# A change to a kernel

A Trainium2 kernel in raw Bass. Each change is traced through the code before it is run; then its result is given, and at the end why.

## The inputs

From the reference program:

~~~python
D_MODEL = 1024
BATCH = 1
SEQ = 256
DEPTH = 2
N_EVEN = (DEPTH + 1) // 2
N_ODD = DEPTH // 2
EPS = 1e-6
LRU_WIDTH = D_MODEL // 2
LRU_BLOCKS = 8
LRU_BLOCK = LRU_WIDTH // LRU_BLOCKS
CONV_W = 4
LRU_C = 8.0
FOX_HEADS = 8
FOX_HEAD_DIM = (D_MODEL // 2) // FOX_HEADS
FOX_WIDTH = FOX_HEADS * FOX_HEAD_DIM
Q_BLOCK = 128
EVEN_SPLITS = [LRU_WIDTH, 2 * LRU_WIDTH, 2 * LRU_WIDTH + FOX_WIDTH, 2 * LRU_WIDTH + 2 * FOX_WIDTH, 2 * LRU_WIDTH + 3 * FOX_WIDTH]
EVEN_IN = 2 * LRU_WIDTH + 3 * FOX_WIDTH + FOX_HEADS
GLA_HEADS = 4
GLA_DK = (D_MODEL // 2) // GLA_HEADS
GLA_DV = D_MODEL // GLA_HEADS
GLA_RANK = 16
GLA_TAU = 16.0
GLA_CHUNK = 64
GLA_KW = GLA_HEADS * GLA_DK
GLA_VW = GLA_HEADS * GLA_DV
ODD_SPLITS = [GLA_KW, 2 * GLA_KW, 2 * GLA_KW + GLA_VW, 2 * GLA_KW + 2 * GLA_VW]
ODD_IN = 2 * GLA_KW + 2 * GLA_VW + GLA_RANK
D_FF = 2816
N_EXPERTS = 8
TOP_K = 2
D_FF_EXPERT = 3584
N_MIXERS = 4
GROUP_W = D_MODEL // N_MIXERS
HEAD_DIM = 64
FFN_RESID = 0.5
SC_WIDTH = 3
def setup_inputs(seed=0):
    out = dict(first_inputs(seed))
    for name, value in second_inputs(seed + 1).items():
        if name != "x":
            out[name + "_2"] = value
    return out
def setup_inputs(seed=0):
    import zlib
    import numpy as np
    out = dict(_drawn_inputs(seed))
    spreads = {}
    factors = {'ev_ga_b': 8.0,
     'ev_gx_b': 8.0,
     'ev_f_b': 84.68,
     'od_gate_b': 8.159,
     'rk_k_a_2': 32.498,
     'od_head_norm': 2.757}
    for name, (base, spread) in spreads.items():
        noise = np.random.default_rng([zlib.crc32(name.encode()), seed]).standard_normal(out[name].shape)
        drawn = base * np.exp(spread * noise) if base else spread * noise
        out[name] = __import__('jax').numpy.asarray(drawn.astype(out[name].dtype))
    for name, factor in factors.items():
        out[name] = (out[name] * factor).astype(out[name].dtype)
    return out
~~~

## The kernel

This version passes the check below. Parts that the changes do not touch are left out, as marked.

~~~python
import math
from contextlib import ExitStack
import concourse.bass as bass
from concourse import mybir
F32 = mybir.dt.float32
F32R = mybir.dt.float32r
ALU = mybir.AluOpType
ACT = mybir.ActivationFunctionType
AX = mybir.AxisListType
P = 128
S = 256
TT = S // P
D = 1024
KT = D // P
F_DENSE = 2816 // P
NE = 8
GW = 512
GROUPS = 3584 // GW
RING = 6
LEAD = 3
EPS = 1e-6
# ... lines 22 to 25 left out
ARENA_W = 19696
EV_COLS = [("col", P)] * 16 + [("row", 512), ("row", 8)]
OD_COLS = [("col", P)] * 8 + [("row", 512)] * 4 + [("row", 16)]
HY_COLS = [("col", P)] * 8 + [("row", 256)] + [("col", P)] * 11
def units(cols):
    x, k = 0, 0
    for kind, n in cols:
        kn = KT if n <= P else 1024 // n
        yield kind == "row", n, [(k + i, x, i * kn, kn) for i in range(KT // kn)]
        x, k = x + n, k + KT // kn
def build(nc, A, out):
    ctx = ExitStack()
    with ctx:
        ctx.enter_context(nc.allow_non_contiguous_dma(reason="small parameter rows"))
        def sb(name, shape, dt=F32):
            return ctx.enter_context(nc.sbuf_tensor(name, shape, dt))
# ... lines 42 to 48 stand in the diff
                ph["units"] = list(units(kw["cols"]))
                at["c"] += sum(len(pieces) for _, _, pieces in ph["units"])
# ... lines 51 to 62 stand in the diff
        EV_OUT = phase("out", w=A["ev_w_out"][0])
        EV_FFN = phase("ffn", tiles=F_DENSE, w1=A["ev_ffn_w1"], w3=A["ev_ffn_w3"], w2=A["ev_ffn_w2"])
        OD_PROJ = phase("proj", w=A["od_w_in"][0], cols=OD_COLS)
        OD_OUT = phase("out", w=A["od_w_out"][0])
        MOE = phase("moe", groups=NE * GROUPS, w1=A["od_exp_w1"][0], w3=A["od_exp_w3"][0], w2=A["od_exp_w2"][0])
        HY = []
        for l in range(2):
            f1 = phase("ffn", tiles=F_DENSE, w1=A["ffn1_w_gate_2"][l:l + 1],
                       w3=A["ffn1_w_up_2"][l:l + 1], w2=A["ffn1_w_down_2"][l:l + 1])
            pr = phase("proj", w=A["w_in_2"][l], cols=HY_COLS)
            ou = phase("out", w=A["w_out_2"][l])
            f2 = phase("ffn", tiles=F_DENSE, w1=A["ffn2_w_gate_2"][l:l + 1],
# ... lines 75 to 78 left out
        for ph in plan:
# ... lines 80 to 87 left out
        XLO = sb("xlo", [P, KT, S], F32R)
        H = sb("h", [P, TT, D])
        HID = sb("hid", [P, 2, S])
        HIDHI = sb("hidhi", [P, 2, S], F32R)
        HIDLO = sb("hidlo", [P, 2, S], F32R)
        SIL = sb("sil", [P, 2, S])
        IDENT = sb("ident", [P, P])
# ... lines 95 to 106 left out
        GBC = sb("gbc", [P, 2, D])
        STAT = sb("stat", [P, 84])
        ARENA_AT = -(-nc.sbuf_base // 32) * 32
        ARENA = sb("arena", [P, ARENA_W])
        HN = ARENA[:, ARENA_W - 2 * D:].rearrange("p (t d) -> p t d", t=TT)
        class Carve:
            def __init__(self):
                self.at = 0
            def __call__(self, *dims, dt=F32, parts=P):
# ... lines 116 to 118 left out
                ap = ARENA[0:parts, self.at:self.at + n]
                self.at += n
                assert self.at <= ARENA_W - 2 * D, self.at
                if len(dims) == 2:
                    ap = ap.rearrange("p (a b) -> p a b", a=dims[0])
# ... lines 124 to 133 stand in the diff
        conv_ready gates_mm sig_ready aexp_ready gelu_ready root_in root_ready spx_ready spe_ready lrk_act small_ready cum_ready cumev_ready
        score_ready logit_ready prob_ready probn_ready probt_ready probt_copied pv_ready
# ... lines 136 to 170 left out
        for l in range(2):
            for n, src in (("sc_conv_w", None), ("rk_mu", None), ("rk_w0", None), ("rk_a0", None), ("rk_k_k", None),
# ... lines 173 to 179 left out
                else:
# ... lines 181 to 187 stand in the diff
            tile, r = row_at[name]
# ... lines 189 to 195 left out
        EV_KEEP = c.at
# ... lines 197 to 206 left out
        AMX, ASUM, AREC = c(16), c(16), c(16)
# ... lines 208 to 239 left out
        HNH = XHI[:, :, :].rearrange("p a b -> p (a b)").rearrange("p (t d) -> p t d", t=TT)
        HNL = XLO[:, :, :].rearrange("p a b -> p (a b)").rearrange("p (t d) -> p t d", t=TT)
        SILG, HIDG, HIDGHI, HIDGLO = (x[:, :, :].rearrange("p a b -> p (a b)") for x in (SIL, HID, HIDHI, HIDLO))
        c.at = over[0] = MOE_OVER
# ... lines 244 to 272 left out
        c.at = HY_EARLY
# ... lines 274 to 276 left out
        c.at = HY_DEC
# ... lines 278 to 281 left out
            def link(ins):
                n[0] += 1
                ins.then_inc(s[name], 1)
                eng.wait_ge(s[name], n[0])
# ... lines 286 to 290 left out
        def _(sp):
# ... lines 292 to 304 left out
            for ph in plan:
# ... lines 306 to 313 left out
                elif ph["kind"] == "moe":
                    for G in range(N_GROUPS + 1):
                        e, g = divmod(G, GROUPS)
                        if G < N_GROUPS:
                            for a, w in enumerate((ph["w1"], ph["w3"])):
                                for j in range(4):
                                    c_ = m_chunk(G, 4 * a + j)
                                    src = w[e][2 * j * P:(2 * j + 2) * P, g * GW:(g + 1) * GW]
# ... lines 322 to 345 left out
            sp.wait_ge(s["h_ready"], 2 * 11)
            sp.dma_start(out[0].rearrange("(t p) d -> p t d", p=P), H[:, :, :]).then_inc(s["out_done"], 16)
# ... lines 348 to 353 left out
        def _(pool):
            link = order(pool, "pool_order")
# ... lines 356 to 361 stand in the diff
            pool.wait_ge(s["ident_ready"], 1)
            link(nc.gpsimd.memset(ROWS[:, :, :], 0.0))
            for dst, src in row_loads:
                pool.dma_start(dst, src).then_inc(s["loads_done"], 16)
            link(nc.gpsimd.memset(GA[:, :, :], 0.0))
            link(nc.gpsimd.memset(GX[:, :, :], 0.0))
            for dst, src in ((GA, A["ev_ga_w"]), (GX, A["ev_gx_w"])):
                for n in range(8):
                    o = 64 * (n % 2)
                    pool.dma_start(dst[o:o + 64, n // 2, o:o + 64], src[0, n]).then_inc(s["loads_done"], 16)
# ... lines 372 to 387 left out
            for lv in range(6):
                half = 1 << lv
# ... lines 390 to 395 left out
            nc.gpsimd.iota(IOTA[:, :], [[1, P]], base=0, channel_multiplier=0,
                           allow_small_or_imprecise_dtypes=True).then_inc(s["consts_ready"], 1)
# ... lines 398 to 441 left out
        def counter():
            n = {}
            def nxt(name, by=1):
                n[name] = n.get(name, 0) + by
                return n[name]
            return nxt
        def last_chunk(ph):
            return ph["c0"] + {"out": KT, "ffn": 3 * ph.get("tiles", 0), "moe": 12 * N_GROUPS}[ph["kind"]] - 1
# ... lines 450 to 452 left out
        def _(pe):
            nxt = counter()
# ... lines 455 to 459 left out
            def x_wait(first, kt):
                if first:
                    pe.wait_ge(s["x_ready"], nxt("x_ready"))
            def project(ph):
                for u, (row, n, pieces) in enumerate(ph["units"]):
                    q = ph["q0"] + u
                    wait(pe, "bank_free", q - 1)
                    for i, _, k0, kn in pieces:
# ... lines 468 to 470 left out
                        for kk in range(kn):
                            kt = k0 + kk
                            x_wait(u == 0, kt)
                            for t in range(TT if row else 1):
                                for a, (w, x) in enumerate(((wh, XHI), (wh, XLO), (wl, XHI))):
# ... lines 476 to 479 left out
                                    else:
                                        last = mm(BANK[q % 2][:, 0:S], w[:, kk, :], x[:, kt, :],
                                                  start=st, stop=sp_)
                        last.then_inc(s["chunk_used"], 1)
            def output(ph):
                for kt in range(KT):
                    c_ = ph["c0"] + kt
                    wait(pe, "lo_ready", c_ + 1)
                    if kt == 0:
                        pe.wait_ge(s["x_ready"], nxt("x_ready", KT))
                    wh, wl = WHI[:, c_ % RING, :], WLO[:, c_ % RING, :]
                    for t in range(TT):
                        for a, (x, w) in enumerate(((XHI, wh), (XHI, wl), (XLO, wh))):
# ... lines 493 to 498 stand in the diff
                for half in range(2):
                    wait(pe, "lo_ready", c_ + half + 1)
                    wh, wl = wslot((slot + half) % RING, KT)
                    for kt in range(KT):
                        if first and half == 0:
                            pe.wait_ge(s["x_ready"], nxt("x_ready"))
                        xh, xl = XHI[:, kt, :], XLO[:, kt, :]
                        for a, (w, x) in enumerate(((wh, xh), (wh, xl), (wl, xh))):
                            last = mm(BANK[qb][:, half * S:half * S + n], w[:, kt, :], x,
                                      start=(kt == 0 and a == 0), stop=(kt == KT - 1 and a == 2))
                    last.then_inc(s["chunk_used"], 1)
            def down(c_, slot, t_, b, banks, start=False, stop=False):
                wait(pe, "lo_ready", c_ + 1)
                wait(pe, "hid_ready", t_ + 1)
                wh, wl = WHI[:, slot % RING, :], WLO[:, slot % RING, :]
                for t, pair in enumerate(banks):
                    for a, (x, w) in enumerate(((HIDHI, wh), (HIDHI, wl), (HIDLO, wh))):
# ... lines 516 to 521 stand in the diff
                cs, qs, ts = ph["c0"], ph["q0"], ph["t0"]
                c_, q, t_ = cs + 6 * m, qs + 2 * m, ts + 2 * m
# ... lines 524 to 537 left out
            def moe_dense():
                def up(c_, slot, prior):
                    if not (isinstance(prior, int) and prior == 0):
                        pe.wait_ge(s["d_hidlo"], 2 * prior)
                    for i in range(8):
                        pe.wait_ge(s["lo_ready"], c_ + i + 1)
                        wh, wl = halves(slot + i)
                        for kk in range(2):
                            kt = 2 * (i % 4) + kk
# ... lines 547 to 551 left out
                        last.then_inc(s["chunk_used"], 1)
# ... lines 553 to 584 left out
            def moe_sparse():
                naux = [0]
                def gather_pair(bank, p, u):
                    src, part = (HNH, HNL)[u // 4], u % 4
                    for q in range(2):
                        kt = 2 * part + q
# ... lines 591 to 595 left out
                def combine(bank, e, t, h):
                    hs = slice(h * 512, (h + 1) * 512)
# ... lines 598 to 620 left out
                def up_half(G, half):
# ... lines 622 to 630 left out
                    bank = BANK[2 * (G % 2) + half]
                    for j in range(4):
# ... lines 633 to 635 left out
                        for kk in range(2):
                            kt = 2 * j + kk
# ... lines 638 to 649 left out
                def down_group(G, first):
# ... lines 651 to 654 left out
                    for j in range(4):
# ... lines 656 to 663 left out
                        last.then_inc(s["chunk_used"], 1)
# ... lines 665 to 678 left out
                down_group(N_GROUPS - 1, m_chunk(N_GROUPS, 0))
                pe.wait_ge(s["yel_ready"], 2 * NE)
# ... lines 681 to 687 stand in the diff
                        for t in range(TT):
                            kt = 2 * b + j
# ... lines 690 to 695 stand in the diff
                    for i in range(4):
                        last = mm(BANK[b + i // 2][:, (i % 2) * S:(i % 2 + 1) * S], w[:, i, :], XC[:, i, :],
# ... lines 698 to 793 left out
            def hybrid(l):
# ... lines 795 to 850 left out
                for lv in R(6):
                    for t in R(TT):
                        m = 12 * l + 2 * lv + t
                        pe.wait_ge(s["lvl_in"], m + 1)
                        for h in R(4):
                            hs = slice(h * P, (h + 1) * P)
# ... lines 857 to 859 left out
                        for h in R(4):
                            hs = slice(h * P, (h + 1) * P)
# ... lines 862 to 908 left out
            pe.wait_ge(s["ident_ready"], 1)
# ... lines 910 to 916 stand in the diff
            for t in range(3):
                last = tr(BANK[5 + t][:, 0:P], ROWS[:, t, :], IDENT[:, :])
            last.then_inc(s["cols_tp"], 1)
# ... lines 920 to 933 stand in the diff
            crowded = pe.value_load(FLAG_I, min_val=0, max_val=1)
            with pe.If(crowded):
                moe_dense()
            with pe.Else():
# ... lines 938 to 950 stand in the diff
            nxt = counter()
            link = order(act, "act_order")
            af = nc.scalar.activation
            top = [0]
            def split_hi(c_, slot, n=1024):
                if isinstance(c_, int):
                    act.wait_ge(raw_full[slot], 16 * (c_ // RING + 1))
                    wait(act, "chunk_used", c_ - RING + 1)
                nc.scalar.copy(WHI[:, slot, 0:n], RAW[:, slot, 0:n]).then_inc(s["hi_ready"], 1)
            def ahead(c_, lead=LEAD, end=N_CHUNKS):
# ... lines 961 to 971 stand in the diff
                    for j in range(2):
                        kt = 2 * b + j
                        af(XHI[:, kt, :], BANK[4 + b][:, j * S:(j + 1) * S], ACT.Copy, scale=col(name, kt))\
                            .then_inc(s["xhi_ready"], 1)
# ... lines 976 to 978 left out
                        ahead(ph["c0"] + i)
# ... lines 980 to 985 stand in the diff
                def split(k, m_):
# ... lines 987 to 989 left out
                    act.wait_ge(s["chunk_used"], cs + k - RING + 1 + 6 * m_)
                    split_hi(None, (cs + k) % RING)
                def silu(t_, m_):
                    act.wait_ge(s["chunk_used"], cs + (3 * t_ + 1 if t_ else 2) + 6 * m_)
                    act.wait_ge(s["bank_free"], qs + t_ - 1 + 2 * m_)
                    b = (qs + t_) % 2
                    af(SIL[:, b, 0:n], BANK[b][:, 0:n], ACT.Silu).then_inc(s["silu_ready"], 1)
# ... lines 997 to 1007 left out
                for j in (T - 2, T - 1):
                    for k in (2, 3, 4):
                        split(3 * j + k, m)
# ... lines 1011 to 1016 stand in the diff
                    if not (isinstance(n, int) and n == 0):
                        act.wait_ge(s["d_hid"], 2 * n)
                    for t in range(TT):
                        af(DSIL[:, t, :], BANK[t][:, :], ACT.Silu).then_inc(s["d_silu"], 1)
# ... lines 1021 to 1024 left out
                top[0] = MOE["c0"] + LEAD
# ... lines 1026 to 1031 left out
                with act.Fori(1, NE) as e:
                    for g in range(GROUPS):
                        first = MOE["c0"] - 4 + 12 * g
                        n = GROUPS * e + g
                        for i in range(12):
                            c_ = first + i + LEAD
                            act.wait_ge(raw_full[c_ % RING], 16 * (c_ // RING + 1) + 16 * (12 * GROUPS // RING) * e)
                            act.wait_ge(s["chunk_used"], c_ - RING + 1 + 12 * GROUPS * e)
# ... lines 1040 to 1046 left out
            def moe_sparse():
# ... lines 1048 to 1067 left out
                def group(G, i):
                    if i == 1:
                        aux(G, 0)
                    if i == 3:
                        act.wait_ge(s["chunk_used"], m_chunk(G, 3) + 1)
                        wait(act, "m_hid", G)
                        af(SILG, BANK[2 * (G % 2)][:, :], ACT.Silu).then_inc(s["m_silu"], 1)
# ... lines 1075 to 1078 left out
                def expert_out(e, used):
                    act.wait_ge(s["chunk_used"], used)
# ... lines 1081 to 1083 left out
                for t in range(TT):
                    act.wait_ge(s["hng_ready"], t + 1)
                    nc.scalar.copy(HNH[:, t, :], HN[:, t, :]).then_inc(s["hnh_ready"], 1)
# ... lines 1087 to 1090 left out
                end = MOE["c0"] + 12 * N_GROUPS + LEAD
# ... lines 1092 to 1096 left out
                        expert_out(G // GROUPS - 1, m_chunk(G, 11) + 1)
                hidden_hi(N_GROUPS - 1)
# ... lines 1099 to 1110 stand in the diff
                act.wait_ge(s["gates_mm"], 1)
                for g, name, b in ((RG, "ga_b", 4), (IG, "gx_b", 6)):
                    for i in range(4):
                        af(g[:, i, :], BANK[b + i // 2][:, (i % 2) * S:(i % 2 + 1) * S], ACT.Sigmoid,
                           bias=col(name, i)).then_inc(s["sig_ready"], 1)
                act.wait_ge(s["sig_ready"], 8)
                act.wait_ge(s["small_ready"], 1)
                for i in range(4):
                    af(AE[:, i, :], RG[:, i, :], ACT.Exp, scale=SPR[:, i:i + 1]).then_inc(s["aexp_ready"], 1)
                    af(TH[:, i, :], RG[:, i, :], ACT.Tanh, scale=SPS[:, i:i + 1]).then_inc(s["aexp_ready"], 1)
                act.wait_ge(s["root_in"], 1)
                af(TH[:, :, :], TH[:, :, :], ACT.Sqrt).then_inc(s["root_ready"], 1)
                for i in range(4):
                    af(YR[:, i, :], YR[:, i, :], ACT.Gelu_apprx_tanh).then_inc(s["gelu_ready"], 1)
# ... lines 1125 to 1130 left out
                for u in range(17):
                    if u < 16:
# ... lines 1133 to 1135 left out
                        af(PR[:, u % 2, 0:n], LG[:, u % 2, 0:n], ACT.Exp, bias=AMX[:, u:u + 1],
                           accum_out=ASUM[:, u:u + 1]).then_inc(s["prob_ready"], 1)
                    if u:
                        copy(u - 1)
            def odd_mixer():
                act.wait_ge(s["nab_ready"], 1)
                af(GE[:, :, :], GE[:, :, :], ACT.Exp).then_inc(s["gexp_ready"], 1)
                act.wait_ge(s["gexp1_ready"], 1)
                af(GE[:, :, :], GE[:, :, :], ACT.Ln).then_inc(s["gln_ready"], 1)
                act.wait_ge(s["bcum_ready"], 1)
                af(EB[:, :, :], BC_[:, :, :], ACT.Exp, scale=1.0 / 16).then_inc(s["bexp_ready"], 1)
                af(ENB[:, :, :], BC_[:, :, :], ACT.Exp, scale=-1.0 / 16).then_inc(s["bexp_ready"], 1)
# ... lines 1148 to 1153 left out
                for t in range(TT):
# ... lines 1155 to 1158 left out
                    for h in range(4):
                        b = ((4, 5), (0, 1))[t][h // 2]
                        af(HN[:, t, h * 256:(h + 1) * 256], BANK[b][:, (h % 2) * 256:(h % 2 + 1) * 256], ACT.Square,
                           scale=256 ** -0.5, accum_out=STAT[:, 8 + 4 * t + h:9 + 4 * t + h]).then_inc(s["o_ssq"], 1)
# ... lines 1163 to 1165 left out
            def hybrid(l):
                act.wait_ge(s["z_sig"], 2 * l + 1)
                af(Z2[:, :, 32:S + 32], Z2[:, :, 32:S + 32], ACT.Sigmoid).then_inc(s["zs_ready"], 1)
                act.wait_ge(s["zn_ready"], l + 1)
                for i in range(2):
                    af(Z1[:, i, :], Z1[:, i, :], ACT.Silu, scale=col(f"cm_ln_w{l}", i),
                       bias=col(f"cm_ln_b{l}", i)).then_inc(s["zs_ready"], 1)
                act.wait_ge(s["pexp_in"], 3 * l + 1)
                af(LRK[0:32, :], CM[0:32, 6, :], ACT.Tanh).then_inc(s["lrk_act"], 1)
                af(LRK[32:64, :], CM[32:64, 6, :], ACT.Copy).then_inc(s["lrk_act"], 1)
                af(LRK[64:128, :], CM[64:128, 6, :], ACT.Sigmoid).then_inc(s["lrk_act"], 1)
# ... lines 1177 to 1184 left out
                af(PP, CB, ACT.Exp, scale=-DECAY_C).then_inc(s["pexp_ready"], 1)
                af(PPV, PPV, ACT.Exp, scale=-DECAY_C).then_inc(s["pexp_ready"], 1)
                af(PIN, CB, ACT.Exp, scale=DECAY_C).then_inc(s["pexp_ready"], 1)
# ... lines 1188 to 1197 left out
                for n in range(4):
                    o = 64 * (n % 2)
                    act.wait_ge(s["rhs_mm"], 4 * l + n + 1)
                    nc.scalar.copy(RHS[o:o + 64, :, :], BANK[0][o:o + 64, 0:256].rearrange("p (h i) -> p h i", h=4))\
                        .then_inc(s["rhs_ready"], 1)
# ... lines 1203 to 1212 stand in the diff
            project(EV_PROJ)
            act.wait_ge(s["cols_ready"], 1)
            even_mixer()
            output(EV_OUT)
            norm()
            gain("norm_ffn0")
            ffn(EV_FFN)
            norm()
# ... lines 1221 to 1225 left out
            norm()
# ... lines 1227 to 1234 left out
            norm()
            for l in range(2):
                f1, pr, ou, f2 = HY[l]
# ... lines 1238 to 1254 stand in the diff
            link = order(dve, "dve_order")
            V_ = nc.vector
            marks = [0]
            def mark(name):
                marks[0] += 1
                V_.memset(STAT[:, 63 + marks[0]:64 + marks[0]], 0.0).then_inc(s[name], 1)
# ... lines 1261 to 1269 left out
            def split_x(src, a, b, inc=0):
                link(V_.tensor_copy(XHI[:, a:b, :], src))
                ins = V_.tensor_tensor(XLO[:, a:b, :], src, XHI[:, a:b, :].bitcast(F32), ALU.subtract)
                if inc:
                    ins.then_inc(s["x_ready"], inc)
            def rsqrt(y, x, tmp, mul=1.0, eps=EPS, floor=False):
                if floor:
                    link(V_.tensor_scalar(x, x, eps, None, ALU.max))
                else:
                    link(V_.tensor_scalar(x, x, mul, eps, ALU.mult, ALU.add))
                link(V_.tensor_scalar(y.bitcast(mybir.dt.int32), x.bitcast(mybir.dt.int32), -0.5, float(0x5F3759DF),
                                      ALU.mult, ALU.add))
                for _ in range(3):
                    link(V_.tensor_tensor(tmp, y, y, ALU.mult))
# ... lines 1284 to 1295 stand in the diff
                    for j in range(2):
                        kt = 2 * b + j
                        V_.scalar_tensor_tensor(XLO[:, kt, :], BANK[4 + b][:, j * S:(j + 1) * S], col(name, kt),
                                                XHI[:, kt, :].bitcast(F32), ALU.mult, ALU.subtract)\
                            .then_inc(s["x_ready"], 1)
            def project(ph, dest):
                for u, (row, n, pieces) in enumerate(ph["units"]):
# ... lines 1303 to 1305 left out
                    dve.wait_ge(s["chunk_used"], ph["c0"] + pieces[-1][0] + 1)
                    if row:
# ... lines 1308 to 1316 left out
            def ffn(ph, m=0, T=None, n=S):
# ... lines 1318 to 1324 left out
                def hidden(j, m_):
# ... lines 1326 to 1330 left out
                    V_.tensor_copy(HIDHI[:, b, 0:n], HID[:, b, 0:n]).then_inc(s["hidhi_made"], 1)
# ... lines 1332 to 1351 left out
            def moe_dense():
# ... lines 1353 to 1369 left out
                with dve.Fori(1, NE) as e:
                    for g in range(GROUPS):
                        first = MOE["c0"] - 4 + 12 * g
# ... lines 1373 to 1379 left out
                        turned(n)
# ... lines 1381 to 1393 stand in the diff
                                            POS[:, t, :].rearrange("p (a b) -> p a b", b=1).broadcast_to([P, NE, P]),
                                            ALU.is_equal)
                last.then_inc(s["psel_ready"], 1)
                for t in range(TT):
                    dve.wait_ge(s["hnh_ready"], t + 1)
                    V_.tensor_tensor(HNL[:, t, :], HN[:, t, :], HNH[:, t, :].bitcast(F32), ALU.subtract)\
# ... lines 1400 to 1404 left out
                def add_expert(bank, e, t, h):
                    hs = slice(h * 512, (h + 1) * 512)
# ... lines 1407 to 1427 left out
                def group(G, i):
# ... lines 1429 to 1434 left out
                    if i == 7:
                        dve.wait_ge(s["m_silu"], G + 1)
                        dve.wait_ge(s["chunk_used"], m_chunk(G, 7) + 1)
# ... lines 1438 to 1445 left out
                end = MOE["c0"] + 12 * N_GROUPS + LEAD
# ... lines 1447 to 1456 left out
                for t in range(TT):
                    for h in range(2):
# ... lines 1459 to 1495 stand in the diff
                link(V_.tensor_tensor(t1, e, t2, ALU.mult))
                link(V_.tensor_tensor(t2, t1, t1, ALU.mult))
                link(V_.tensor_scalar(t3, t2, 1.0 / 15, None, ALU.mult))
                for k in (13, 11, 9, 7, 5, 3):
                    link(V_.scalar_tensor_tensor(t3, t3, 1.0 / k, t2, ALU.add, ALU.mult))
                link(V_.scalar_tensor_tensor(t3, t3, 1.0, t1, ALU.add, ALU.mult))
# ... lines 1502 to 1574 left out
            def odd_mixer():
# ... lines 1576 to 1616 left out
                for t in range(TT):
                    dve.wait_ge(s["o_ssq"], 4 * (t + 1))
                    rsqrt(STAT[:, 24 + 4 * t:28 + 4 * t], STAT[:, 8 + 4 * t:12 + 4 * t], STAT[:, 54:58])
                    for h in range(4):
                        b = ((4, 5), (0, 1))[t][h // 2]
                        hs = slice(h * 256, (h + 1) * 256)
# ... lines 1623 to 1669 left out
            def hybrid(l):
# ... lines 1671 to 1799 left out
                for n in R(3):
                    dve.wait_ge(s["sn_mm"], 3 * l + n + 1)
                    new, old = 4 * ((n + 1) % 2), 4 * (n % 2)
                    src = BANK[2][:, 0:256].rearrange("p (h i) -> p h i", h=4)
                    dst = ST2[:, new:new + 4, :]
                    if n:
                        link(V_.tensor_tensor(dst, ST2[:, old:old + 4, :], src, ALU.add))
                        src = dst
# ... lines 1808 to 1826 left out
                dve.wait_ge(s["x_ready"], KT * (9 + 4 * l))
                mark("mixer_done")
            dve.wait_ge(s["first_tp"], 1)
            V_.tensor_copy(FIRST_COLS, BANK[0][:, 0:KT]).then_inc(s["first_ready"], 1)
# ... lines 1831 to 1833 left out
            dve.wait_ge(s["first_ready"], 1)
# ... lines 1835 to 1837 left out
            dve.wait_ge(s["cols_tp"], 1)
            for t in range(3):
                last = V_.tensor_copy(COLS[:, t, :], BANK[5 + t][:, 0:P])
            last.then_inc(s["cols_ready"], 1)
            dve.wait_ge(s["cols_ready"], 1)
            even_mixer()
            output(EV_OUT)
            residual(EV_OUT)
            norm()
            gain("norm_ffn0")
            ffn(EV_FFN)
            residual(EV_FFN)
            norm()
            gain("norm_mix1")
            project(OD_PROJ, od_dest)
            odd_mixer()
# ... lines 1854 to 1866 stand in the diff
            mark("mixer_done")
            for l in range(2):
                f1, pr, ou, f2 = HY[l]
# ... lines 1870 to 1886 stand in the diff
        'ffn1_pre_g_2', 'ffn1_w_gate_2', 'ffn1_w_up_2', 'ffn1_w_down_2', 'ffn1_post_g_2', 'mix_pre_g_2', 'w_in_2',
# ... lines 1888 to 1891 left out
_OUTS = [((1, S, D), 'float32')]
# ... lines 1893 to 1911 left out
~~~

## The check

Each version is built for the chip and then run in the instruction-level simulator with its race detector on. The run must end, and the outputs must be finite and agree with the reference within bounds. A version can fail by a data race, a semaphore race, a deadlock, NaN or inf, wrong values, a read of memory that it has not written, or a refusal by the build. The simulator fills memory that was never written with NaN and refuses most reads of bytes that still belong to an earlier tile.

## Change 1, to the kernel above

~~~diff
--- before.py
+++ after.py
@@ -42,7 +42,7 @@
         def sem(name):
             return ctx.enter_context(nc.semaphore(name))
         plan = []
-        at = {"c": 0, "q": 0, "t": 0}
+        at = {"c": 0, "q": 0, "t": 0, "y": 0}
         def phase(kind, **kw):
             ph = dict(kind=kind, c0=at["c"], q0=at["q"], t0=at["t"], **kw)
             if kind == "proj":
@@ -51,12 +51,15 @@
                 at["q"] += len(ph["units"])
             elif kind == "out":
                 at["c"] += KT
+                at["y"] += 1
             elif kind == "moe":
                 at["c"] += 12 * kw["groups"]
             else:
                 at["c"] += 3 * kw["tiles"]
                 at["q"] += kw["tiles"]
                 at["t"] += kw["tiles"]
+                at["y"] += 1
+            ph["y"] = at["y"]
             plan.append(ph)
             return ph
         EV_PROJ = phase("proj", w=A["ev_w_in"][0], cols=EV_COLS)
@@ -124,10 +127,14 @@
                 elif len(dims) == 3:
                     ap = ap.rearrange("p (a b c) -> p a b c", a=dims[0], b=dims[1])
                 return ap
-        BANK = [ctx.enter_context(nc.psum_tensor(f"bank{i}", [P, 512], F32)) for i in range(8)]
+        BANKS = ctx.enter_context(nc.psum_tensor("bank", [P, 8, 512], F32))
+        BANK = [BANKS[:, i, :] for i in range(8)]
         YB = [[BANK[4 + 2 * t + h] for h in range(2)] for t in range(TT)]
+        YT = [BANKS[:, 4 + 2 * t:6 + 2 * t, :].rearrange("p a b -> p (a b)") for t in range(TT)]
+        DIAG = HID[:, :, 0:P]
+        EPS_COL, SCRATCH_COL = STAT[:, 60:61], STAT[:, 61:62]
         names = """hi_ready lo_ready chunk_used bank_free silu_ready hid_made hidhi_made
-        hid_ready h_ready ssq_ready hn_ready tp_ready xhi_ready x_ready ident_ready first_tp first_ready consts_ready cols_tp cols_ready
+        hid_ready h_ready y_ready ssq_ready root_of_ssq y_ssq y_gained y_mean root_of_y diag_ready tp_ready xhi_ready x_ready ident_ready first_tp first_ready consts_ready cols_tp cols_ready
         loads_done gbc_used dve_order act_order pool_order router_ready msk_ready pos_mm flag_ready
         hng_ready hnh_ready hnl_ready psel_ready first_gath xgh_ready xgl_ready m_silu m_hid m_tp m_hidhi m_hidlo
         aux_mm aux_free yeh_ready yel_ready last_comb d_silu d_hid d_tp d_hidhi d_hidlo
@@ -181,7 +188,7 @@
                     a = vec(a)
                 rows_of(f"{n}{l}", a, 1 + l)
         rows_of("gate_b", vec(A["od_gate_b"][0]), 1)
-        FIRST_ROWS, FIRST_COLS = HID[0:KT, 0, 0:P], HID[:, 1, 0:KT]
+        FIRST_ROWS, FIRST_COLS = SIL[0:KT, 0, 0:P], SIL[:, 1, 0:KT]
         def col(name, i=0):
             if name == "norm_mix0":
                 return FIRST_COLS[:, i:i + 1]
@@ -356,6 +363,7 @@
             def select(t, op, fill_, pattern, base, cm):
                 link(nc.gpsimd.affine_select(out=t, in_=t, compare_op=op, fill=fill_, base=base, pattern=pattern,
                                              channel_multiplier=cm))
+            link(nc.gpsimd.memset(EPS_COL, EPS))
             link(nc.gpsimd.memset(IDENT[:, :], 0.0))
             nc.gpsimd.affine_select(out=IDENT[:, :], in_=IDENT[:, :], compare_op=ALU.not_equal, fill=1.0, base=0,
                                     pattern=[[-1, P]], channel_multiplier=1).then_inc(s["ident_ready"], 1)
@@ -493,6 +501,8 @@
                             for h in range(2):
                                 last = mm(YB[t][h][:, :], x[:, kt, t * P:(t + 1) * P], w[:, h * 512:(h + 1) * 512],
                                           start=(kt == 0 and a == 0), stop=(kt == KT - 1 and a == 2))
+                        if kt == KT - 1 and t < TT - 1:
+                            last.then_inc(s["y_ready"], 1)
                     last.then_inc(s["chunk_used"], 1)
             def up(c_, slot, q, qb, first, n):
                 wait(pe, "bank_free", q - 1)
@@ -516,6 +526,8 @@
                         for h in range(2):
                             last = mm(pair[h][:, :], x[:, b, t * P:(t + 1) * P], w[:, h * 512:(h + 1) * 512],
                                       start=(start and a == 0), stop=(stop and a == 2), skip_group_check=True)
+                    if stop and t < TT - 1:
+                        last.then_inc(s["y_ready"], 1)
                 last.then_inc(s["chunk_used"], 1)
             def ffn(ph, m=0, T=None, first=True, n=S, banks=YB, start=True):
                 T = T or ph["tiles"]
@@ -681,7 +693,7 @@
                 for t in range(TT):
                     for h in range(2):
                         combine(BANK[2 * t + h], NE - 1, t, h).then_inc(s["last_comb"], 1)
-            def turn(src, src_ready, row=False):
+            def turn(src, src_ready):
                 pe.wait_ge(s[src_ready], nxt(src_ready))
                 for b in range(4):
                     for j in range(2):
@@ -690,6 +702,16 @@
                             last = tr(BANK[4 + b][:, (2 * j + t) * P:(2 * j + t + 1) * P],
                                       src[:, t, kt * P:(kt + 1) * P], IDENT[:, :])
                     last.then_inc(s["tp_ready"], 1)
+            def turn_norm():
+                for t in range(TT):
+                    pe.wait_ge(s["diag_ready"], nxt("diag_ready"))
+                    for b in range(4):
+                        for j in range(2):
+                            kt = 2 * b + j
+                            last = mm(BANK[4 + b][:, (2 * j + t) * P:(2 * j + t + 1) * P],
+                                      H[:, t, kt * P:(kt + 1) * P], DIAG[:, t, :], start=True, stop=True)
+                        if t == TT - 1:
+                            last.then_inc(s["tp_ready"], 1)
             def even_mixer():
                 pe.wait_ge(s["conv_ready"], 1)
                 for w, b in ((GA, 4), (GX, 6)):
@@ -910,7 +932,7 @@
             pe.wait_ge(first_loaded, 16)
             tr(BANK[0][:, 0:KT], FIRST_ROWS, IDENT[0:KT, 0:KT]).then_inc(s["first_tp"], 1)
             pe.wait_ge(s["first_ready"], 1)
-            turn(HN, "hn_ready")
+            turn_norm()
             project(EV_PROJ)
             pe.wait_ge(s["consts_ready"], 1)
             pe.wait_ge(s["loads_done"], 16 * N_LOADS)
@@ -920,14 +942,14 @@
             pe.wait_ge(s["cols_ready"], 1)
             even_mixer()
             output(EV_OUT)
-            turn(HN, "hn_ready")
+            turn_norm()
             ffn(EV_FFN)
-            turn(HN, "hn_ready")
+            turn_norm()
             project(OD_PROJ)
             odd_mixer()
             turn(OG, "og_ready")
             output(OD_OUT)
-            turn(HN, "hn_ready")
+            turn_norm()
             router()
             nxt("x_ready", KT)
             pe.wait_ge(s["flag_ready"], 1)
@@ -938,13 +960,13 @@
                 moe_sparse()
             for l in range(2):
                 f1, pr, ou, f2 = HY[l]
-                turn(HN, "hn_ready")
+                turn_norm()
                 ffn(f1)
-                turn(HN, "hn_ready")
+                turn_norm()
                 project(pr)
                 hybrid(l)
                 output(ou)
-                turn(HN, "hn_ready")
+                turn_norm()
                 ffn(f2)
         @block.scalar
         def _(act):
@@ -961,11 +983,17 @@
                 while top[0] < min(c_ + lead + 1, end):
                     split_hi(top[0], top[0] % RING, words(top[0]))
                     top[0] += 1
+            def load_root():
+                af(SCRATCH_COL, EPS_COL, ACT.Sqrt)
             def norm():
                 for t in range(TT):
                     act.wait_ge(s["h_ready"], nxt("h_ready"))
-                    af(HN[:, t, :], H[:, t, :], ACT.Square, scale=D ** -0.5, accum_out=STAT[:, t:t + 1])\
-                        .then_inc(s["ssq_ready"], 1)
+                    mean_square(t)
+            def mean_square(t):
+                af(HN[:, t, :], H[:, t, :], ACT.Square, scale=D ** -0.5, accum_out=STAT[:, t:t + 1])\
+                    .then_inc(s["ssq_ready"], 1)
+                act.wait_ge(s["ssq_ready"], nxt("ssq_ready"))
+                af(STAT[:, 34 + t:35 + t], STAT[:, t:t + 1], ACT.Sqrt, bias=EPS_COL).then_inc(s["root_of_ssq"], 1)
             def gain(name):
                 for b in range(4):
                     act.wait_ge(s["tp_ready"], nxt("tp_ready"))
@@ -980,6 +1008,7 @@
             def output(ph):
                 for i in range(KT):
                     ahead(ph["c0"] + i)
+                load_root()
             def ffn(ph, m=0, T=None, n=S):
                 T = T or ph["tiles"]
                 cs, qs = ph["c0"], ph["q0"]
@@ -1011,6 +1040,7 @@
                     silu(j, m)
                 split(3 * T + 2, m)
                 top[0] = min(cs + 3 * ph["tiles"] + LEAD, N_CHUNKS)
+                load_root()
             def moe_dense():
                 def silus(n, used):
                     act.wait_ge(s["chunk_used"], used)
@@ -1099,12 +1129,20 @@
                 for i in range(4):
                     ahead(m_chunk(N_GROUPS, i), LEAD, end)
                 expert_out(NE - 1, m_chunk(N_GROUPS, 3) + 1)
-            def post(c_):
-                act.wait_ge(s["chunk_used"], c_ + 1)
-                for t in range(TT):
+            def post(ph):
+                for t in range(TT):
+                    if t < TT - 1:
+                        act.wait_ge(s["y_ready"], ph["y"])
+                    else:
+                        act.wait_ge(s["chunk_used"], last_chunk(ph) + 1)
                     for h in range(2):
-                        af(HN[:, t, h * 512:(h + 1) * 512], YB[t][h][:, :], ACT.Square, scale=D ** -0.5,
-                           accum_out=STAT[:, 4 + 2 * t + h:5 + 2 * t + h]).then_inc(s["ssq_ready"], 1)
+                        if h:
+                            act.wait_ge(s["y_gained"], nxt("y_gained", 2) - 1)
+                        af(XLO[:, 4 * t + 2 * h:4 * t + 2 * h + 2, :].rearrange("p a b -> p (a b)"), YB[t][h][:, :],
+                           ACT.Square, scale=D ** -0.5, accum_out=STAT[:, 4 + 2 * h + t:5 + 2 * h + t])                            .then_inc(s["y_ssq"], 1)
+                for t in range(TT):
+                    act.wait_ge(s["y_mean"], nxt("y_mean"))
+                    af(STAT[:, 18 + t:19 + t], STAT[:, 8 + t:9 + t], ACT.Sqrt).then_inc(s["root_of_y"], 1)
             def even_mixer():
                 act.wait_ge(s["spx_ready"], 1)
                 af(SPE[:, :], SPN[:, :], ACT.Exp).then_inc(s["spe_ready"], 1)
@@ -1203,10 +1241,11 @@
                     act.wait_ge(s["sa_mm"], 4 * l + n + 1)
                     nc.scalar.copy(SA[o:o + 64, :, :], BANK[1][o:o + 64, 0:256].rearrange("p (h i) -> p h i", h=4))\
                         .then_inc(s["sa_ready"], 1)
+            act.wait_ge(s["ident_ready"], 1)
+            load_root()
             for t in range(TT):
                 act.wait_ge(x_loaded[t], 16)
-                af(HN[:, t, :], H[:, t, :], ACT.Square, scale=D ** -0.5, accum_out=STAT[:, t:t + 1])\
-                    .then_inc(s["ssq_ready"], 1)
+                mean_square(t)
             ahead(-1)
             act.wait_ge(s["first_ready"], 1)
             gain("norm_mix0")
@@ -1238,17 +1277,17 @@
                 norm()
                 gain(f"ffn1_pre{l}")
                 ffn(f1)
-                post(last_chunk(f1))
+                post(f1)
                 norm()
                 gain(f"mix_pre{l}")
                 project(pr)
                 hybrid(l)
                 output(ou)
-                post(last_chunk(ou))
+                post(ou)
                 norm()
                 gain(f"ffn2_pre{l}")
                 ffn(f2)
-                post(last_chunk(f2))
+                post(f2)
         @block.vector
         def _(dve):
             nxt = counter()
@@ -1284,12 +1323,21 @@
                     link(V_.tensor_tensor(tmp, tmp, x, ALU.mult))
                     link(V_.tensor_scalar(tmp, tmp, -0.5, 1.5, ALU.mult, ALU.add))
                     link(V_.tensor_tensor(y, y, tmp, ALU.mult))
-            def norm():
-                dve.wait_ge(s["ssq_ready"], nxt("ssq_ready", TT))
-                rsqrt(STAT[:, 2:4], STAT[:, 0:2], STAT[:, 54:56])
-                for t in range(TT):
-                    last = V_.tensor_scalar(HN[:, t, :], H[:, t, :], STAT[:, 2 + t:3 + t], None, ALU.mult)
-                last.then_inc(s["hn_ready"], 1)
+            def inverse_root(root, at, half, whole):
+                x, y, h, c_ = (STAT[:, at + 2 * i:at + 2 * i + 1] for i in range(4))
+                link(V_.reciprocal(y, root))
+                link(V_.tensor_scalar(h, y, x, y, ALU.mult, ALU.mult))
+                link(V_.tensor_scalar(c_, h, -half, whole, ALU.mult, ALU.add))
+                return y, c_
+            def norm(keep=False):
+                for t in range(TT):
+                    dve.wait_ge(s["ssq_ready"], nxt("ssq_ready"))
+                    link(V_.tensor_scalar(STAT[:, 36 + t:37 + t], STAT[:, t:t + 1], EPS, None, ALU.add))
+                    dve.wait_ge(s["root_of_ssq"], nxt("root_of_ssq"))
+                    y, c_ = inverse_root(STAT[:, 34 + t:35 + t], 36 + t, 0.5, 1.5)
+                    V_.tensor_scalar(DIAG[:, t, :], IDENT[:, :], y, c_, ALU.mult, ALU.mult).then_inc(s["diag_ready"], 1)
+                    if keep:
+                        link(V_.tensor_tensor(STAT[:, 2 + t:3 + t], y, c_, ALU.mult))
             def gain(name):
                 for b in range(4):
                     dve.wait_ge(s["xhi_ready"], nxt("xhi_ready", 2))
@@ -1381,13 +1429,13 @@
                 top[0] = m_chunk(N_GROUPS, 0) + LEAD
                 for i in range(4):
                     ahead(m_chunk(N_GROUPS, i))
-                dve.wait_ge(s["chunk_used"], last_chunk(MOE) + 1)
-                add_y()
+                residual(MOE)
             def moe_sparse():
                 naux = [0]
                 dve.wait_ge(gbc_full[0], 16)
                 for t in range(TT):
-                    V_.tensor_tensor(HN[:, t, :], HN[:, t, :], GBC[:, 0, :], ALU.mult).then_inc(s["hng_ready"], 1)
+                    V_.scalar_tensor_tensor(HN[:, t, :], H[:, t, :], STAT[:, 2 + t:3 + t], GBC[:, 0, :], ALU.mult,
+                                            ALU.mult).then_inc(s["hng_ready"], 1)
                 for t in range(TT):
                     last = V_.tensor_tensor(PSEL[:, t, :, :],
                                             IOTA[:, :].rearrange("p (a b) -> p a b", a=1).broadcast_to([P, NE, P]),
@@ -1459,37 +1507,41 @@
                         dve.wait_ge(s["last_comb"], 2 * t + h + 1)
                         last = add_expert(BANK[2 * t + h], NE - 1, t, h)
                     last.then_inc(s["h_ready"], 1)
-            def add_y():
-                for t in range(TT):
-                    for h in range(2):
-                        hs = slice(h * 512, (h + 1) * 512)
-                        last = V_.tensor_tensor(H[:, t, hs], H[:, t, hs], YB[t][h][:, :], ALU.add)
-                    last.then_inc(s["h_ready"], 1)
+            def y_wait(ph, t):
+                if ph["kind"] != "moe" and t < TT - 1:
+                    dve.wait_ge(s["y_ready"], ph["y"])
+                else:
+                    dve.wait_ge(s["chunk_used"], last_chunk(ph) + 1)
             def residual(ph):
-                dve.wait_ge(s["chunk_used"], last_chunk(ph) + 1)
-                add_y()
+                for t in range(TT):
+                    y_wait(ph, t)
+                    V_.tensor_tensor(H[:, t, :], H[:, t, :], YT[t], ALU.add).then_inc(s["h_ready"], 1)
             ngbc = [0]
             def gains_wait():
                 i = ngbc[0]
                 dve.wait_ge(gbc_full[i % 2], 16 * (i // 2 + 1))
                 ngbc[0] += 1
                 return i % 2
-            def post(resid):
-                dve.wait_ge(s["ssq_ready"], nxt("ssq_ready", 4))
+            def post(ph, resid):
                 gi = gains_wait()
-                link(V_.tensor_tensor(STAT[:, 10:12], STAT[:, 4:8:2], STAT[:, 5:8:2], ALU.add))
-                rsqrt(STAT[:, 12:14], STAT[:, 10:12], STAT[:, 54:56])
-                link(V_.tensor_scalar(STAT[:, 12:14], STAT[:, 12:14], resid, None, ALU.mult))
-                for t in range(TT):
-                    for h in range(2):
+                for t in range(TT):
+                    y_wait(ph, t)
+                    for h in (1, 0):
+                        if h == 0:
+                            dve.wait_ge(s["y_ssq"], nxt("y_ssq"))
                         hs = slice(h * 512, (h + 1) * 512)
-                        last = V_.scalar_tensor_tensor(HN[:, t, hs], YB[t][h][:, :], STAT[:, 12 + t:13 + t],
-                                                       GBC[:, gi, hs], ALU.mult, ALU.mult)
-                    if t == TT - 1:
-                        last.then_inc(s["gbc_used"], 1)
-                dve.wait_ge(s["gbc_used"], ngbc[0])
-                for t in range(TT):
-                    V_.tensor_tensor(H[:, t, :], H[:, t, :], HN[:, t, :], ALU.add).then_inc(s["h_ready"], 1)
+                        V_.tensor_tensor(HN[:, t, hs], YB[t][h][:, :], GBC[:, gi, hs], ALU.mult)                            .then_inc(s["y_gained"], 1)
+                    dve.wait_ge(s["y_ssq"], nxt("y_ssq"))
+                    V_.tensor_scalar(STAT[:, 8 + t:9 + t], STAT[:, 4 + t:5 + t], STAT[:, 6 + t:7 + t], EPS,
+                                     ALU.add, ALU.add).then_inc(s["y_mean"], 1)
+                mark("gbc_used")
+                for t in range(TT):
+                    dve.wait_ge(s["root_of_y"], nxt("root_of_y"))
+                    y, c_ = inverse_root(STAT[:, 18 + t:19 + t], 8 + t, 0.5 * resid, 1.5 * resid)
+                    link(V_.tensor_tensor(STAT[:, 16 + t:17 + t], y, c_, ALU.mult))
+                    dve.wait_ge(s["y_gained"], nxt("y_gained", 2))
+                    V_.scalar_tensor_tensor(H[:, t, :], HN[:, t, :], STAT[:, 16 + t:17 + t], H[:, t, :], ALU.mult,
+                                            ALU.add).then_inc(s["h_ready"], 1)
             def log1p(dst, e, t1, t2, t3):
                 link(V_.tensor_scalar(t1, e, 2.0, None, ALU.add))
                 link(V_.reciprocal(t2, t1))
@@ -1854,13 +1906,16 @@
             gain("head_norm")
             output(OD_OUT)
             residual(OD_OUT)
-            norm()
+            norm(keep=True)
             gain("norm_ffn1")
             router()
-            dve.wait_ge(s["ssq_ready"], nxt("ssq_ready", TT))
             gi = gains_wait()
-            rsqrt(STAT[:, 2:4], STAT[:, 0:2], STAT[:, 54:56])
             for t in range(TT):
+                dve.wait_ge(s["ssq_ready"], nxt("ssq_ready"))
+                link(V_.tensor_scalar(STAT[:, 36 + t:37 + t], STAT[:, t:t + 1], EPS, None, ALU.add))
+                dve.wait_ge(s["root_of_ssq"], nxt("root_of_ssq"))
+                y, c_ = inverse_root(STAT[:, 34 + t:35 + t], 36 + t, 0.5, 1.5)
+                link(V_.tensor_tensor(STAT[:, 2 + t:3 + t], y, c_, ALU.mult))
                 V_.scalar_tensor_tensor(H[:, t, :], H[:, t, :], STAT[:, 2 + t:3 + t], GBC[:, gi, :], ALU.mult,
                                         ALU.mult).then_inc(s["h_ready"], 1)
             mark("gbc_used")
@@ -1870,17 +1925,17 @@
                 norm()
                 gain(f"ffn1_pre{l}")
                 ffn(f1)
-                post(0.5)
+                post(f1, 0.5)
                 norm()
                 gain(f"mix_pre{l}")
                 project(pr, hy_dest)
                 hybrid(l)
                 output(ou)
-                post(1.0)
+                post(ou, 1.0)
                 norm()
                 gain(f"ffn2_pre{l}")
                 ffn(f2)
-                post(0.5)
+                post(f2, 0.5)
 _INS = ['x', 'norm_mix', 'norm_ffn', 'norm_final', 'ev_w_in', 'ev_conv_w', 'ev_conv_b', 'ev_ga_w', 'ev_ga_b',
         'ev_gx_w', 'ev_gx_b', 'ev_lambda', 'ev_f_b', 'ev_w_out', 'ev_ffn_w1', 'ev_ffn_w3', 'ev_ffn_w2', 'od_w_in',
         'od_gate_w2', 'od_gate_b', 'od_head_norm', 'od_w_out', 'od_router', 'od_exp_w1', 'od_exp_w3', 'od_exp_w2',
~~~

### Trace

1. Hunks in order.
- A `y` counter joins the phase plan.
- Eight PSUM tensors become `BANKS` [P, 8, 512], with views `BANK` and `YT`. `DIAG` lies over HID, and STAT columns 60 and 61 get names. `hn_ready` goes and seven semaphores arrive.
- `FIRST_ROWS` and `FIRST_COLS` move from HID to SIL.
- Pool fills `EPS_COL`.
- PE: `output` and `down` increment `y_ready`, and `turn_norm` replaces `turn(HN, ...)`.
- ACT: `load_root`, `mean_square` and a new `post`.
- DVE: `inverse_root`, per-tile `norm`, `residual` by tile, a new `post`, sparse HN taken from H, and a per-tile final norm.

2. Do the `y_ready` counts agree? EV_OUT gets y=1, EV_FFN 2, OD_OUT 3, MOE keeps 3, then f1, ou, f2 get 4, 5, 6 and the second layer 7, 8, 9. PE adds one per `output` (kt=7, t=0) and one per `down` with `stop`. Whether `ffn` passes `stop` exactly once is in left-out lines; as it closes the accumulation group, one call is the natural reading. `moe_dense` waits on `d_hidlo` and not `hid_ready`, so the `down` shown does not fit it, though its own lines are left out. For MOE, `y_wait` takes `chunk_used`. The counts agree.

3. Can DVE read banks 4 and 5 while PE still writes? In `output`, t is outside a and h, so after `y_ready` only banks 6 and 7 (t=1, kt=7) remain. `down` has the same order. The Trainium skill's PSUM page keys collisions on bank and quadrant, and PE matmuls complete in program order, so the increment on the last t=0 matmul covers those before it. `YT[0]` covers exactly banks 4 and 5, 1024 fp32. The advanced-details page says one instruction may read several banks. DVE has one PSUM input there, H being in SBUF.

4. `post`, ACT against DVE, t=0. ACT reads bank 4 (h=0) while DVE reads bank 5 (h=1). ACT h=1 waits `y_gained` 2-1=1, which DVE's h=1 gives. DVE h=0 waits `y_ssq` 1, which ACT's h=0 gives. DVE then waits `y_ssq` 2. At t=1 the banks are 6 and 7; ACT waits 4-1=3 and DVE waits 3, then 4. The next post begins at 5 on both. DVE's later `nxt("y_gained", 2)` gives 2 and 4, then 6 and 8. ACT waits `y_mean` only after all squares, and DVE gives both `y_mean` increments without needing a root. No cycle and no shared bank.

5. ACT now uses XLO as scratch for the squares. Is PE still reading XLO? After `y_ready` in `output`, PE still has kt=7, t=1, which reads `XLO[:, 7, 128:256]`. At t=0 ACT writes rows 0:2 and 2:4; rows 4:6 and 6:8 follow only after `chunk_used`. The kt 0 to 3 matmuls are earlier in PE's order. In `ffn`, `down` reads HIDHI and HIDLO, and XLO was read by `up` before. DVE's next XLO writes come after its `y_ssq` waits. Disjoint and ordered.

6. Does `inverse_root` hold together? Post: at=8+t gives x, y, h, c at 8, 10, 12, 14 (+t), root 18+t, result 16+t. The accumulators go to 4+2h+t, so 4+t and 6+t, which are the two summed. Norm: 36, 38, 40, 42 (+t), root 34+t. Nothing overlaps. The value is (1/r)(1.5-0.5x/r²), a Newton step, with resid folded into both constants. x includes EPS in both uses: norm adds it on DVE, and ACT adds it through `bias=EPS_COL`. Every intermediate on DVE is linked; `y` and `c_` are two fp32 pointer scalars, a legal pair.

7. `DIAG` and IDENT. DVE reads IDENT; does it wait for Pool? ACT waits `ident_ready` before its first `mean_square`, and DVE waits `ssq_ready`, so the order carries over. The `EPS_COL` memset is linked before IDENT, so ACT sees it too. HID's earlier contents: FIRST_* moved to SIL, first used in EV_FFN, after the gain that reads it. The next HID write in `hidden` follows `chunk_used` from matmuls that follow `turn_norm` on PE. The previous `turn_norm` ended before `tp_ready`, hence before `xhi_ready` and DVE's next norm. No overlap in time.

8. `turn_norm`. out = H[tok, d].T @ DIAG[tok, tok] = [d, tok] scaled per token, 128×128 into columns (2j+t)·128. Each matmul has start and stop true, and each writes different columns, so clearing the bank's bits loses no sum. Both operands are F32. `tp_ready` comes once per b, at t=1: four, as `gain` expects. While ACT reads bank 4, PE writes banks 5 to 7.

9. Can `turn_norm` at t=0 write banks 6 and 7 while tile 1's Y is still being read? `diag_ready` comes from a DVE instruction after `residual` or `post` has issued both tiles on that FIFO, with linked instructions between that wait for DVE's own increments. ACT's squares of banks 6 and 7 precede `y_mean`, hence `root_of_y` and the H update. PE reads H[0] after the norm, and H is next written only after `y_ready` or `chunk_used` of a later phase. In the sparse branch the expert adds follow PE's turn. Safe.

10. HN. Post's DVE writes follow the ACT Square of the previous norm, and ACT's next Square on HN[t] waits for `h_ready`, which comes after DVE read HN[t]. Sparse HN is H·STAT[2+t]·GBC, with STAT[2:4] written under `keep` and linked. The router between is left out and could touch those columns; nothing printed does. In the final norm ACT has read H[t] before `ssq_ready`, so the in-place write is ordered.

11. `h_ready`: three residuals, MoE, the final norm and six posts make 11 pairs, matching `2 * 11`. `gbc_used` still rises once per post, through `mark`, after both GBC reads of both tiles.

12. `mark` consumes STAT columns 64 to 83, twenty in all, and six calls are added. Printed calls come to the two in `hybrid`, one `gbc_used` and one `mixer_done`, so ten with the new ones; others may stand in left-out lines. The limit is not shown to be exceeded. `load_root` rewrites column 61 on ACT, and between two such writes ACT waits on its own `ssq_ready`.

13. Weighing. No fault follows from the printed lines. The remaining doubts are the hidden marks, hidden uses of STAT columns and hidden references to `hn_ready`. The riskiest new access is the ACT write to XLO in `post` during PE's last `output` matmuls; it is closed by the slice `XLO[:, 4 * t + 2 * h:4 * t + 2 * h + 2, :]` with the `y_ready` and `chunk_used` waits. The forecast is that the version passes.

Verdict before the run: it passes the check (chance of passing: 80 in 100).

### Result

The version passed the check. It also gave the right result on a Trainium2 chip.

## Why change 1 passed

A near version failed with a data race:

~~~text
PsumBankConflict: PSUM bank conflict (core 0): Activation READ(bank) and the earlier DVE READ(bank) both use PSUM bank 4, partitions 0-31, and nothing orders them: the earlier instruction is DVE instruction #1574 and engine Activation is only synchronized with DVE instructions through #1572.
Prior Instruction I-23788 : DVE TensorTensor wait:S[y_ready]>=4 out=[dt.float32@arena_set+17648:[[19696, 128], [1, 1024]]] in=[dt.float32@bank_set+2048:[[4096, 128], [1, 1024]], dt.float32@gbc_set:[[2048, 128], [1, 1024]]] op=AluOpType.mult 
[cut]
~~~

From that version to this one (the hunks that bear on the fault; 3 others are left out):

~~~diff
--- before.py
+++ after.py
@@ -135,5 +135,5 @@
         EPS_COL, SCRATCH_COL = STAT[:, 60:61], STAT[:, 61:62]
         names = """hi_ready lo_ready chunk_used bank_free silu_ready hid_made hidhi_made
-        hid_ready h_ready y_ready ssq_ready root_of_ssq y_ssq root_of_y diag_ready tp_ready xhi_ready x_ready ident_ready first_tp first_ready consts_ready cols_tp cols_ready
+        hid_ready h_ready y_ready ssq_ready root_of_ssq y_ssq y_gained y_mean root_of_y diag_ready tp_ready xhi_ready x_ready ident_ready first_tp first_ready consts_ready cols_tp cols_ready
         loads_done gbc_used dve_order act_order pool_order router_ready msk_ready pos_mm flag_ready
         hng_ready hnh_ready hnl_ready psel_ready first_gath xgh_ready xgl_ready m_silu m_hid m_tp m_hidhi m_hidlo
@@ -1136,8 +1136,12 @@
                     else:
                         act.wait_ge(s["chunk_used"], last_chunk(ph) + 1)
-                    af(XLO[:, 4 * t:4 * t + 4, :].rearrange("p a b -> p (a b)"), YT[t], ACT.Square, scale=D ** -0.5,
-                       accum_out=STAT[:, 4 + t:5 + t]).then_inc(s["y_ssq"], 1)
-                    act.wait_ge(s["y_ssq"], nxt("y_ssq"))
-                    af(STAT[:, 6 + t:7 + t], STAT[:, 4 + t:5 + t], ACT.Sqrt, bias=EPS_COL).then_inc(s["root_of_y"], 1)
+                    for h in range(2):
+                        if h:
+                            act.wait_ge(s["y_gained"], nxt("y_gained", 2) - 1)
+                        af(XLO[:, 4 * t + 2 * h:4 * t + 2 * h + 2, :].rearrange("p a b -> p (a b)"), YB[t][h][:, :],
+                           ACT.Square, scale=D ** -0.5, accum_out=STAT[:, 4 + 2 * h + t:5 + 2 * h + t])                            .then_inc(s["y_ssq"], 1)
+                for t in range(TT):
+                    act.wait_ge(s["y_mean"], nxt("y_mean"))
+                    af(STAT[:, 18 + t:19 + t], STAT[:, 8 + t:9 + t], ACT.Sqrt).then_inc(s["root_of_y"], 1)
             def even_mixer():
                 act.wait_ge(s["spx_ready"], 1)
@@ -1524,13 +1527,18 @@
                 for t in range(TT):
                     y_wait(ph, t)
-                    last = V_.tensor_tensor(HN[:, t, :], YT[t], GBC[:, gi, :], ALU.mult)
-                last.then_inc(s["gbc_used"], 1)
-                for t in range(TT):
+                    for h in (1, 0):
+                        if h == 0:
+                            dve.wait_ge(s["y_ssq"], nxt("y_ssq"))
+                        hs = slice(h * 512, (h + 1) * 512)
+                        V_.tensor_tensor(HN[:, t, hs], YB[t][h][:, :], GBC[:, gi, hs], ALU.mult)                            .then_inc(s["y_gained"], 1)
                     dve.wait_ge(s["y_ssq"], nxt("y_ssq"))
-                    y, c_ = inverse_root(STAT[:, 4 + t:5 + t], STAT[:, 6 + t:7 + t], 8 + t, 0.5 * resid, 1.5 * resid,
-                                         "root_of_y", nxt("root_of_y"))
+                    V_.tensor_scalar(STAT[:, 8 + t:9 + t], STAT[:, 4 + t:5 + t], STAT[:, 6 + t:7 + t], EPS,
+                                     ALU.add, ALU.add).then_inc(s["y_mean"], 1)
+                mark("gbc_used")
+                for t in range(TT):
+                    dve.wait_ge(s["root_of_y"], nxt("root_of_y"))
+                    y, c_ = inverse_root(STAT[:, 18 + t:19 + t], 8 + t, 0.5 * resid, 1.5 * resid)
                     link(V_.tensor_tensor(STAT[:, 16 + t:17 + t], y, c_, ALU.mult))
-                    if t == 0:
-                        dve.wait_ge(s["gbc_used"], ngbc[0])
+                    dve.wait_ge(s["y_gained"], nxt("y_gained", 2))
                     V_.scalar_tensor_tensor(H[:, t, :], HN[:, t, :], STAT[:, 16 + t:17 + t], H[:, t, :], ALU.mult,
                                             ALU.add).then_inc(s["h_ready"], 1)
~~~

The weak place is `post`, where ACT squares Y and DVE multiplies Y by the gains, both straight from PSUM. The rule is in the Trainium skill's PSUM page and in the message: two engines must not use one bank and quadrant unordered, two reads included.

The near version let ACT square `YT[t]` while DVE multiplied `YT[t]`, both started at t=0 by `y_ready`. Its message names that pair: a DVE TensorTensor at `bank_set+2048`, which is 4·512, so it spans banks 4 and 5, and an Activation READ of bank 4.

This version works one whole bank, half of a Y tile, at a time. At t=0 ACT takes bank 4 (h=0) while DVE, looping `for h in (1, 0)`, takes bank 5. DVE enters bank 4 only after `dve.wait_ge(s["y_ssq"], nxt("y_ssq"))` meets 1. ACT enters bank 5 only after `act.wait_ge(s["y_gained"], nxt("y_gained", 2) - 1)` meets 1. At t=1 banks 6 and 7 swap the same way at 3 and 3.

Within a tile, each first read needs nothing from the other engine's second, so no cycle forms. `YT` remains in `residual`, where DVE alone reads Y.

The trace in hindsight. The forecast was right. Step 4 decided it: the bank swap with waits 1, 2, then 3, 4, and no cycle.

Step 6 says "Every intermediate on DVE is linked". In `post` the sum into `STAT[:, 8 + t:9 + t]` is not linked; it carries `y_mean`, and ACT's root and `root_of_y` order its later use. The same step's `bias=EPS_COL` holds only for the root in `mean_square`: in `post` DVE adds EPS in that sum, and ACT's Sqrt has no bias.

Step 13 ranked the XLO scratch write as riskiest; the near version broke at the bank sharing, which step 4 had closed.

The pass settles for the checker the doubts left on hidden lines: `stop` in `ffn`, other marks, STAT columns, and references to `hn_ready`. Steps 2, 10 and 12 rested there on left-out code.

To carry over. When a change lets two engines read the same PSUM result at once, list the banks each instruction spans and find the wait that orders every shared bank, reads against reads included. If the engines swap halves, run both wait counts by hand to rule out a cycle.
